# A change to a kernel

A Trainium2 kernel in raw Bass. Each change is traced through the code before it is run; then its result is given, and at the end why.

## The inputs

From the reference program:

~~~python
D_MODEL = 1024
BATCH = 1
SEQ = 1024
DEPTH = 1
D_MIX = D_MODEL
D_LRU = D_MIX // 2
LRU_BLOCKS = 8
LRU_BLOCK = D_LRU // LRU_BLOCKS
LRU_C = 8.0
CONV_W = 4
CONV_LEFT = 2
N_ATT_HEADS = 4
D_ATT = D_MIX - D_LRU
HEAD_DV = D_ATT // N_ATT_HEADS
HEAD_DK = HEAD_DV // 2
QK_W = N_ATT_HEADS * 2 * HEAD_DK
D_IN_PROJ = 2 * D_LRU + 2 * QK_W + D_ATT
SPLITS = [D_LRU, 2 * D_LRU, 2 * D_LRU + QK_W, 2 * D_LRU + 2 * QK_W]
N_BUCKETS = 32
MAX_DISTANCE = 128
Q_BLOCK = 128
N_EXPERTS = 16
EC_FACTOR = 2
D_FF_EXPERT = D_MODEL
EPS = 1e-6
D_PLE = 256
D_MIX_2 = 2 * D_MODEL
D_SSM = D_MIX_2 // 2
D_CONF = D_MIX_2 - D_SSM
SSM_HEAD_DIM = 64
SSM_HEADS = D_SSM // SSM_HEAD_DIM
SSM_GROUPS = 2
SSM_HPG = SSM_HEADS // SSM_GROUPS
SSM_STATE = 128
SSM_CONV_K = 4
CHUNK = 128
CONF_K = 31
LN_EPS = 1e-5
RMS_EPS = 1e-5
COLS = (D_SSM,
        D_SSM,
        SSM_GROUPS * SSM_STATE,
        SSM_GROUPS * SSM_STATE,
        SSM_HEADS,
        2 * D_CONF,
        D_CONF)
def setup_inputs(seed=0):
    out = dict(first_inputs(seed))
    for name, value in second_inputs(seed + 1).items():
        if name != "x":
            out[name + "_2"] = value
    return out
def setup_inputs(seed=0):
    import zlib
    import numpy as np
    out = dict(_drawn_inputs(seed))
    spreads = {}
    factors = {'lru_b_a': 2.707,
     'g_q': 8.0,
     'g_k': 8.0,
     'lambda_qk': 4.237,
     'g_attn_out': 6.791,
     'rel_bias': 4.001,
     'g_norm2': 3.363}
    for name, (base, spread) in spreads.items():
        noise = np.random.default_rng([zlib.crc32(name.encode()), seed]).standard_normal(out[name].shape)
        drawn = base * np.exp(spread * noise) if base else spread * noise
        out[name] = jnp.asarray(drawn.astype(out[name].dtype))
    for name, factor in factors.items():
        out[name] = (out[name] * factor).astype(out[name].dtype)
    return out
~~~

## The kernel

This version passes the check below. Parts that the changes do not touch are left out, as marked.

~~~python
import math
import numpy as np
import concourse.bass as bass
from concourse import mybir
from contextlib import ExitStack
F32 = mybir.dt.float32
F32R = mybir.dt.float32r
U32 = mybir.dt.uint32
ALU = mybir.AluOpType
ACT = mybir.ActivationFunctionType
AX = mybir.AxisListType
P = 128
D = 1024
S = 1024
KD = D // P
NT = S // P
HALF = 512
EPS = 1e-6
NLRU = 4
HEADS = 4
DK = 64
NB = 32
NEAR = 3 * P
BIAS_W = (NT - 1) * P + S
LAM_INIT = 0.8 - 0.6 * math.exp(0.0)
# ... lines 26 to 40 left out
def program(nc, A, one_hot, out):
    def dram(name, shape):
        return nc.dram_tensor(name, shape, F32, kind="Internal").ap()
    bias_rows = dram("bias_rows", (HEADS, P * HALF))
# ... lines 45 to 57 left out
    U_GATE1 = len(units)
# ... lines 59 to 84 left out
    with ctx:
# ... lines 86 to 88 left out
        def sem(name, kept=False):
            s = nc.alloc_semaphore(name=name)
            if not kept:
                first_block_sems.append(s)
            return s
# ... lines 94 to 99 left out
        def rounded(name, first, shape):
            return nc.alloc_sbuf_tensor_at(name, shape, F32R, offset=ARENA + first * 4096)
        ident = sb("ident", [P, P])
        ones = sb("ones", [P, P])
# ... lines 104 to 109 left out
        Q = ctx.enter_context(nc.psum_tensor("Q", [P, 8, HALF], F32))
        def tiles(first, count=1, width=1024):
            a = arena[:, first * 1024:first * 1024 + count * width]
            return a.rearrange("p (k n) -> p k n", k=count) if count > 1 else a
        def bank2(pair):
            return Q[:, 2 * pair:2 * pair + 2, :].rearrange("p a b -> p (a b)")
# ... lines 116 to 132 left out
        qk_gain = small_cols(2)
        lam_in = small_cols(4)
        lam_pr = small_cols(4)
        lam = small_cols(2)
# ... lines 137 to 141 left out
        eps_col = small_cols(1)
# ... lines 143 to 159 left out
        def v_link(ins):
            counts["v"] += 1
            ins.then_inc(v_done, 1)
            nc.vector.wait_ge(v_done, counts["v"])
# ... lines 164 to 167 left out
        def g_link(ins):
            counts["g"] += 1
            ins.then_inc(g_done, 1)
            nc.gpsimd.wait_ge(g_done, counts["g"])
        def log1p(link, out, e, s, s2):
            link(nc.vector.tensor_scalar_add(s, e, 2.0))
            link(nc.vector.reciprocal(s, s))
            link(nc.vector.tensor_tensor(s, s, e, ALU.mult))
            link(nc.vector.tensor_tensor(s2, s, s, ALU.mult))
            link(nc.vector.tensor_scalar(out, s2, 2.0 / 15, 2.0 / 13, ALU.mult, ALU.add))
# ... lines 178 to 207 left out
        def unit(pe, u):
            pe.wait_ge(w_ready[u % NU], unit_level(u))
            return ring[u % NU]
        def moe_slot(s):
            return W[:, s, :].rearrange("p (k n) -> p k n", k=4) if s < NU else tiles(26 + 4 * (s - NU), 4)
        x_sb = tiles(0, 8)
# ... lines 214 to 220 stand in the diff
        row_cols = tiles(14)[:, 0:3 * KD]
        mod_cols = tiles(14)[:, 3 * KD:5 * KD]
        c_in = sem("c_in")
        row_in = sem("row_in")
        mod_in = sem("mod_in")
        small_in = sem("small_in")
# ... lines 227 to 231 left out
        for i in range(6):
            used_at[U_GATE1 + i] = (mod_mm, 5 + i)
# ... lines 234 to 245 left out
        def bc_row(v, n):
            return v.rearrange("(o n) -> o n", o=1).broadcast_to((P, n))
        def mod_product(pe, w, bank):
            for k in range(KD // GROUPS):
                for g in range(GROUPS):
                    kg = KD // GROUPS * g + k
                    ins = nc.tensor.matmul(Q[P // 4 * g:P // 4 * g + P // 4, bank, :], c_bc[:, kg], w[:, kg],
                                           start=k == 0, stop=k == KD // GROUPS - 1)
            ins.then_inc(mod_mm, 1)
        def small_loads(queue):
# ... lines 256 to 258 left out
            for j in range(4):
                col(conv_w[:, NLRU * j:NLRU * j + NLRU], A["conv_w"][0, j, 0].rearrange("(m p) -> p m", p=P))
            col(conv_b, A["conv_b"][0].rearrange("(m p) -> p m", p=P))
# ... lines 262 to 273 left out
        with nc.Block() as block:
# ... lines 275 to 283 left out
            def _(act):
                act.dma_start(c_col, A["c"][0].rearrange("(k p) -> p k", p=P), allow_slow_non_contiguous=True).then_inc(c_in, 16)
                act.dma_start(row_stack[0:2 * KD], A["b_mod"][0, 0:2 * D].rearrange("(m p) -> m p", p=P)).then_inc(row_in, 16)
                act.dma_start(row_stack[2 * KD:], A["g_norm1"][0].rearrange("(m p) -> m p", p=P)).then_inc(row_in, 16)
# ... lines 288 to 304 left out
            def _(pool):
# ... lines 306 to 310 left out
                nc.gpsimd.memset(eps_col, EPS).then_inc(consts, 1)
# ... lines 312 to 317 left out
            def _(dve):
# ... lines 319 to 329 left out
                for t in range(NT):
# ... lines 331 to 333 left out
                    if t % 2:
                        dve.wait_ge(tr_mm, t)
                        nc.vector.tensor_copy(hT[:, :, P * (t - 1):P * t],
                                              bank2(0).rearrange("p (k n) -> p k n", k=KD)).then_inc(tr_even, 1)
# ... lines 338 to 376 left out
        qk = tiles(24, 8)
# ... lines 378 to 416 left out
        with nc.Block() as block:
            @block.sync
            def _(sync):
                sync.wait_ge(h_scaled, KD)
                for d in range(2):
                    for g, name in enumerate(("lru_w_a", "lru_w_x")):
                        for half in range(2):
                            src = A[name][0, d].rearrange("(b two) c n -> two c b n", two=2)[half]
                            sync.dma_start(gate_w[DK * half:DK * half + DK, 2 * d + g], src).then_inc(gate_in, 16)
# ... lines 426 to 487 left out
            def _(dve):
                def scaled(k):
                    nc.vector.tensor_scalar(h_whole[:, k], hT[:, k], mod_cols[:, KD + k:KD + k + 1],
                                            mod_cols[:, k:k + 1], ALU.mult, ALU.add).then_inc(h_scaled, 1)
# ... lines 492 to 495 left out
                def in_rest(f):
                    dve.wait_ge(in_high_ready, f + 1)
                    src, high, low = feature_parts(f) if f < FEATURES else v_parts(f - FEATURES)
                    nc.vector.tensor_tensor(low, src, high.bitcast(F32), ALU.subtract).then_inc(in_low_ready, 1)
                def copy_x(m):
                    dve.wait_ge(proj_mm, m + 1)
                    nc.vector.tensor_copy(x_lru[:, m, LEFT:LEFT + S], bank2(m)).then_inc(proj_v, 1)
# ... lines 503 to 515 left out
                def recurrence(j):
# ... lines 517 to 519 left out
                    nc.vector.scalar_tensor_tensor(t_r, t_r, 1.0, t_t, ALU.add, ALU.mult).then_inc(ratio_ready, 1)
# ... lines 521 to 576 left out
            def _(act):
                def h_first(k):
                    act.wait_ge(h_scaled, k + 1)
                    nc.scalar.activation(h1_high[:, k], h_whole[:, k], ACT.Copy).then_inc(h1_high_ready, 1)
                def in_first(f):
# ... lines 582 to 590 left out
                    nc.scalar.activation(high, src, ACT.Copy).then_inc(in_high_ready, 1)
                def evacuate(f):
                    n = feature_at(f)
                    act.wait_ge(proj_mm, n + 1)
                    if f < 8:
                        nc.scalar.activation(z_gelu[f - 4], bank2(n % 4), ACT.Gelu_apprx_tanh).then_inc(proj_s, 1)
                    else:
                        nc.scalar.activation(qk[:, f - 8], bank2(n % 4), ACT.Copy).then_inc(proj_s, 1)
                def gates(j):
# ... lines 600 to 602 left out
                    for g, dst in enumerate((t_r, t_i)):
# ... lines 604 to 606 left out
                        nc.scalar.activation(dst, bank2(n % 4), ACT.Sigmoid, bias=lru_b[:, b0:b0 + 1])\
# ... lines 608 to 610 left out
                    nc.scalar.activation(t_a, t_r, ACT.Exp, scale=c8[:, c0:c0 + 1])
                    nc.scalar.activation(t_t, t_r, ACT.Tanh, scale=c8n[:, c0:c0 + 1])
                    nc.scalar.activation(t_r, t_r, ACT.Exp, scale=c16[:, c0:c0 + 1]).then_inc(gates_ready, 1)
# ... lines 614 to 623 left out
                nc.scalar.activation(e_, e_, ACT.Exp, scale=-1.0).then_inc(lam_exp, 1)
                for f in (5, 6):
                    in_first(f)
                for j in range(STEPS):
# ... lines 628 to 631 left out
                    nc.scalar.activation(t_r, t_r, ACT.Sqrt).then_inc(root_ready, 1)
# ... lines 633 to 639 left out
        hot = tiles(6)[0:NB, 0:HALF]
        table_bc = tiles(7)[0:NB, 0:HEADS * P].rearrange("b (h p) -> b h p", h=HEADS)
        bias_near = [tiles(14 + h // 2)[:, HALF * (h % 2):HALF * (h % 2) + HALF] for h in range(HEADS)]
        bias_all = arena[:, 16 * 1024:16 * 1024 + HEADS * BIAS_W].rearrange("p (h n) -> p h n", h=HEADS)
        hot_in, table_ready = sem("hot_in"), sem("table_ready")
        near_mm, near_ready = sem("near_mm"), sem("near_ready")
# ... lines 646 to 654 stand in the diff
        def y_rest(dve, m):
# ... lines 656 to 662 stand in the diff
        part_ready = sem("part_ready")
        row_mm = sem("row_mm")
        mod_added = sem("mod_added")
        scale_made = sem("scale_made")
        def mod_half(u):
            return mod_rows[u - u % 2][:, HALF * (u % 2):HALF * (u % 2) + HALF]
        with nc.Block() as block:
# ... lines 670 to 687 stand in the diff
                    ins = nc.gpsimd.affine_select(out=a, in_=a, compare_op=ALU.is_equal, fill=0.0, base=base,
                                                  pattern=pattern, channel_multiplier=per_row)
                    ins.then_inc(masks, 1)
# ... lines 691 to 710 stand in the diff
                        pe.wait_ge(mod_added, i)
# ... lines 712 to 742 stand in the diff
                    act.wait_ge(mod_mm, 5 + i)
# ... lines 744 to 766 stand in the diff
                    m = mod_half(4 + i)
                    dve.wait_ge(row_mm, i + 1)
                    nc.vector.tensor_tensor(m, Q[:, 4, :], m, ALU.add).then_inc(mod_added, 1)
                for h in range(HEADS):
                    ins = nc.vector.tensor_copy(table_bc[:, h], table_h[0:NB, h:h + 1].broadcast_to((NB, P)))
                ins.then_inc(table_ready, 1)
                nc.vector.tensor_tensor(lam_pr[0:DK, 0:2], lam_in[0:DK].rearrange("p (a b) -> p a b", b=2)[:, :, 0],
                                        lam_in[0:DK].rearrange("p (a b) -> p a b", b=2)[:, :, 1],
# ... lines 775 to 807 stand in the diff
        score_mm = sem("score_mm")
        max_ready = sem("max_ready")
        exp_ready = sem("exp_ready")
        w_row = sem("w_row")
        wT_mm, wT_ready = sem("wT_mm"), sem("wT_ready")
        pv_mm, o_ready = sem("pv_mm"), sem("o_ready")
        v_att = sem("v_att")
        o_rows = tiles(24, HEADS).rearrange("p h (t n) -> p h t n", t=NT)
        o_square = tiles(23)[:, HALF:HALF + P]
        o_ssq, o_inv = (arena[:, 38 * 1024 + HEADS * NT * j:38 * 1024 + HEADS * NT * (j + 1)] for j in range(2))
        SPARE = (U_OUT + 2) % NU
        W1_EARLY = rounded("out_high1", 10, [P, KD // 2, HALF])
# ... lines 820 to 824 left out
        def out_first(act, n, k):
            act.wait_ge(w_ready[(U_OUT + n) % NU], unit_level(U_OUT + n))
            src, high, _ = out_parts(n, k)
            nc.scalar.activation(high, src, ACT.Copy).then_inc(out_high_ready, 1)
        def out_rest(dve, n, k):
            dve.wait_ge(out_high_ready, KD * n + k + 1)
            src, high, low = out_parts(n, k)
            nc.vector.tensor_tensor(low, src, high.bitcast(F32), ALU.subtract).then_inc(out_low_ready, 1)
        SPLIT_AT = 20
        with nc.Block() as block:
            @block.tensor
            def _(pe):
                def scores(i):
                    h, t = divmod(i, NT)
                    for j in range(2):
                        if i:
                            pe.wait_ge(max_ready, 2 * (i - 1) + j + 1)
                        rows = slice(DK * j, DK * j + DK)
                        for half in range(2):
                            ins = nc.tensor.matmul(Q[:, 2 * j + half, :], qk[rows, h, P * t:P * t + P],
                                                   qk[rows, 4 + h, HALF * half:HALF * half + HALF],
# ... lines 846 to 873 left out
            def _(dve):
                def maxima(i):
                    h, t = divmod(i, NT)
                    bias = bias_all[:, h, P * (NT - 1 - t):P * (NT - 1 - t) + S]
# ... lines 878 to 941 left out
        att_high, att_low = rounded("att_high", 28, [P, HEADS, S]), rounded("att_low", 24, [P, HEADS, S])
# ... lines 943 to 964 left out
                                                                         "aff_tr", "affT_ready"))
        top_ready, top_tr, top_kept = sem("top_ready"), sem("top_tr"), sem("top_kept")
        late_part = tiles(0)[:, 0:HALF]
        late_row = tiles(1)
        late_row_ready = sem("late_row_ready")
        uses(U_OUT, out_mm, NT, 2)
# ... lines 971 to 976 stand in the diff
                for t in range(NT):
                    sync.wait_ge(x2_ready, t + 1)
                    sync.dma_start(tokens_acc[P * t:P * t + P], x2[:, t]).then_inc(x2_stored, 16)
                    sync.wait_ge(h2_ready, t + 1)
                    sync.dma_start(ffn_in[P * t:P * t + P], h2[t % 4]).then_inc(h2_stored, 16)
# ... lines 982 to 988 left out
            def _(pe):
                def three(n, t, k):
                    bank, at = Q[:, (NT * n + t) % 4, :], slice(P * t, P * t + P)
# ... lines 992 to 1013 left out
                def turn(t):
# ... lines 1015 to 1017 left out
                    else:
                        pe.wait_ge(att_low_ready, HEADS)
# ... lines 1020 to 1068 left out
            def _(act):
                nc.scalar.activation(o_inv, o_ssq, ACT.Sqrt, bias=eps_col, scale=1.0 / P).then_inc(osq_ready, 1)
                for m in range(2, NLRU):
                    nc.scalar.activation(y_high[m][:], y_lru[:, m], ACT.Copy).then_inc(ylru_high_ready, 1)
# ... lines 1073 to 1091 left out
                nc.scalar.activation(aff_pair, aff_pair, ACT.Exp).then_inc(exped, 1)
                for i in range(2):
# ... lines 1094 to 1096 left out
                    nc.scalar.activation(late_part, Q[:, 0, :], ACT.Copy).then_inc(part_ready, 1)
# ... lines 1098 to 1101 left out
            def _(pool):
                for i in range(2):
                    m = mod_half(10 + i)
                    pool.wait_ge(late_row_ready, i + 1)
                    nc.gpsimd.tensor_tensor(m, m, late_row[:, HALF * i:HALF * i + HALF], ALU.add)
            @block.vector
            def _(dve):
                def add_mix(n, t):
                    i = NT * n + t
                    dve.wait_ge(out_mm, i + 1)
                    half = slice(HALF * n, HALF * n + HALF)
# ... lines 1113 to 1117 left out
                    ins = nc.vector.tensor_tensor(x2[:, t, half], x2[:, t, half], gated[i % 2], ALU.add)
# ... lines 1119 to 1123 left out
                def head_rest(h):
                    dve.wait_ge(att_high_ready, h + 1)
                    nc.vector.scalar_tensor_tensor(att_low[:, h], bank2(2 + h % 2), go_col,
                                                   att_high[:, h].bitcast(F32), ALU.mult, ALU.subtract)\
                        .then_inc(att_low_ready, 1)
                dve.wait_ge(osq_ready, 1)
                v_link(nc.vector.reciprocal(o_inv, o_inv))
# ... lines 1131 to 1136 left out
                head_rest(1)
                scale_head(3)
                head_rest(2)
                head_rest(3)
                for k in range(KD // 2):
                    out_rest(dve, 1, k)
# ... lines 1143 to 1150 stand in the diff
                    v_link(nc.vector.reciprocal(rstd[:, t:t + 1], rstd[:, t:t + 1]))
                    if t >= 4:
                        dve.wait_ge(h2_stored, 16 * (t - 3))
                        dve.wait_ge(h2_tr, t - 3)
                    v_link(nc.vector.scalar_tensor_tensor(h2[t % 4], x2[:, t], rstd[:, t:t + 1], SCALE2,
                                                          ALU.mult, ALU.mult))
                    nc.vector.tensor_tensor(h2[t % 4], h2[t % 4], SHIFT2, ALU.add).then_inc(h2_ready, 1)
# ... lines 1158 to 1162 left out
                nc.vector.tensor_tensor(aff, raw, top.broadcast_to((P, 2, HT, E)), ALU.subtract).then_inc(shifted, 1)
                dve.wait_ge(exped, 1)
                v_link(nc.vector.tensor_reduce(total, aff, AX.X, ALU.add))
                v_link(nc.vector.reciprocal(total, total))
# ... lines 1167 to 1180 left out
                v_link(nc.vector.tensor_tensor(best_f, top_f[0:E], late_f, ALU.subtract))
                v_link(nc.vector.tensor_tensor(best_f, best_f, early, ALU.mult))
                nc.vector.tensor_tensor(best_f, best_f, late_f, ALU.add).then_inc(top_ready, 1)
# ... lines 1184 to 1187 left out
        x_high, x_low = rounded("x_high", 4, [P, KD, P]), rounded("x_low", 5, [P, KD, P])
        h_high, h_low = rounded("h_high", 6, [P, KD, P]), rounded("h_low", 7, [P, KD, P])
        NB_C = 4
        w_high = [rounded(f"w_high{j}", f, [P, 2, D]) for j, f in enumerate((8, 10, 14, 16))]
        w_low = [rounded(f"w_low{j}", f, [P, 2, D]) for j, f in enumerate((18, 20, 22, 24))]
# ... lines 1193 to 1220 left out
        with nc.Block() as block:
# ... lines 1222 to 1296 left out
            def _(act):
                def rounded_turn(dst):
                    return nc.scalar.activation(dst[:], bank2(3).rearrange("p (k n) -> p k n", k=KD), ACT.Copy)
                def high(r, j):
# ... lines 1301 to 1304 left out
                    nc.scalar.activation(split_of(r, j)[0][:], chunk_src(r, j), ACT.Copy).then_inc(high_ready, 1)
                def silu(r, first=False):
# ... lines 1307 to 1309 left out
                    nc.scalar.activation(silu_a, bank2(0), ACT.Silu).then_inc(sa_ready, 1)
# ... lines 1311 to 1342 left out
            def _(dve):
                def low(r, j):
                    wh, wl = split_of(r, j)
                    dve.wait_ge(high_ready, nth(r, j) + 1)
                    nc.vector.tensor_tensor(wl[:], chunk_src(r, j), wh[:].bitcast(F32), ALU.subtract).then_inc(low_v, 1)
# ... lines 1348 to 1405 left out
            def _(pool):
# ... lines 1407 to 1412 left out
                def scatter(e):
# ... lines 1414 to 1416 left out
                    nc.gpsimd.indirect_dma_start(
                        out=tokens_acc, out_offset=bass.IndirectOffsetOnAxis(ap=idx[:, e:e + 1], axis=0),
                        in_=y_e, in_offset=None, compute_op=ALU.add).then_inc(y_added, 16)
# ... lines 1420 to 1446 left out
        with nc.Block() as block:
# ... lines 1448 to 1461 left out
            def _(act):
                act.dma_start(emb_g, bc_row(A["ln_emb_g_2"], D)).then_inc(vec_in, 16)
                act.dma_start(emb_b, bc_row(A["ln_emb_b_2"], D)).then_inc(vec_in, 16)
# ... lines 1465 to 1482 left out
                for t in range(NT):
                    act.wait_ge(emb_var, t + 1)
                    nc.scalar.activation(rstd[:, t:t + 1], mv[:, 1:2], ACT.Sqrt, bias=eps5_col).then_inc(emb_root, 1)
# ... lines 1486 to 1506 left out
            def _(dve):
                def low_part(t):
                    dve.wait_ge(emb_T, t + 1)
                    cols_t = slice(P * t, P * t + P)
                    nc.vector.tensor_tensor(hT_low[:, :, cols_t], bank2(t % 2).rearrange("p (k n) -> p k n", k=KD),
                                            hT_high[:, :, cols_t].bitcast(F32), ALU.subtract).then_inc(emb_T_low, 1)
                dve.wait_ge(vec_in, 32)
                for t in range(NT):
# ... lines 1515 to 1523 left out
                    nc.vector.scalar_tensor_tensor(xt[:, t], xt[:, t], rstd[:, t:t + 1], emb_b,
                                                   ALU.mult, ALU.add).then_inc(emb_ready, 1)
# ... lines 1526 to 1607 left out
        with nc.Block() as block:
# ... lines 1609 to 1671 left out
            def _(act):
# ... lines 1673 to 1676 left out
                def high_part(i):
# ... lines 1678 to 1683 left out
                    nc.scalar.activation(high, src, ACT.Copy).then_inc(split_high, 1)
                def squares():
                    act.wait_ge(in2_mm, place["mean", 0] + 1)
                    for k in range(KD):
# ... lines 1688 to 1690 left out
                        nc.scalar.activation(conf_sq[k % 2], conf[:, k], ACT.Square).then_inc(sq_ready2, 1)
                def conf_silu(k):
                    act.wait_ge(conf_scaled, k + 1)
                    nc.scalar.activation(conf[:, k], conf[:, k], ACT.Silu, bias=vecs[:, k, 38:39],
                                         scale=vecs[:, k, 37:38]).then_inc(conf_act, 1)
                nc.scalar.activation(dt_cols[:, 1:2], dt_cols[:, 1:2], ACT.Exp).then_inc(rate_ready, 1)
                for todo, what in act_list:
                    if todo == "high":
                        high_part(what)
                        if what == DT_AT + 3:
                            act.wait_ge(dt_folded, 16 * NT)
                            s_link(nc.scalar.activation(dt_e, dt_f, ACT.Abs))
                            nc.scalar.activation(dt_e, dt_e, ACT.Exp, scale=-1.0).then_inc(dt_exp, 1)
                        if what == DT_AT + 4:
                            act.wait_ge(seg_shift, 1)
                            nc.scalar.activation(dt_q, dt_q, ACT.Exp, scale=-1.0).then_inc(seg_e, 1)
# ... lines 1707 to 1755 left out
            def _(dve):
# ... lines 1757 to 1768 left out
                def gated_value(what):
# ... lines 1770 to 1772 left out
                    nc.vector.scalar_tensor_tensor(u_sb[:, m % U_HELD], bank2(n % 4), vecs[:, m, 40:41],
                                                   sig, ALU.add, ALU.mult).then_inc(in2_v, 1)
# ... lines 1775 to 1796 left out
                def low_part(i):
                    src, high, low = split_of2(i)
                    dve.wait_ge(split_high, i + 1)
                    nc.vector.tensor_tensor(low, src, high.bitcast(F32), ALU.subtract).then_inc(split_low, 1)
# ... lines 1801 to 1844 left out
                for k in range(KD):
                    nc.vector.scalar_tensor_tensor(conf[:, k], bank2(n % 4), -1.0 / D, conf[:, k],
                                                   ALU.mult, ALU.add).then_inc(centred, 1)
# ... lines 1848 to 1885 left out
        with nc.Block() as block:
# ... lines 1887 to 1958 left out
            def _(act):
                for i in range(STEPS):
                    c, g = divmod(i, 2)
                    if g == 0:
# ... lines 1963 to 1965 left out
                        nc.scalar.activation(turned[c % 2], Q[:, 2, 0:256], ACT.Copy).then_inc(turned_ready, 1)
# ... lines 1967 to 1975 left out
                    nc.scalar.activation(grown[i % 3], bank2(2), ACT.Exp).then_inc(grown_ready, 1)
                    act.wait_ge(relu_ready, i + 1)
                    nc.scalar.activation(decayed[i % 3], decayed[i % 3], ACT.Exp, scale=-1.0).then_inc(decay_ready, 1)
# ... lines 1979 to 1983 left out
            def _(dve):
# ... lines 1985 to 2033 left out
                def update(i):
                    c, g = divmod(i, 2)
                    if c < NT - 1:
# ... lines 2037 to 2041 left out
                        nc.vector.tensor_tensor(sg, sg, Q[:, 7, :], ALU.add).then_inc(state_ready, 1)
# ... lines 2043 to 2097 left out
        def root_2(act, t):
            act.wait_ge(var2, t + 1)
            nc.scalar.activation(rstd[:, t:t + 1], mv[:, 1:2], ACT.Sqrt, bias=eps5_col).then_inc(root2_, 1)
        with nc.Block() as block:
            @block.sync
            def _(sync):
# ... lines 2104 to 2106 left out
                for dst, v in ((b_out, A["b_out_2"][0]), (ln1_g, A["ln1_g_2"][0])):
                    sync.dma_start(dst, bc_row(v, D)).then_inc(rows_in, 16)
                send_units(sync, U_OUT2 + 2)
                rows_of = h_emb.rearrange("(t p) d -> p t d", p=P)
                sync.wait_ge(ysum_ready, 2)
                for t in (0, 4):
                    sync.dma_start(res[:, t:t + 3], rows_of[:, t:t + 3]).then_inc(res_in[0], 16)
                sync.wait_ge(ysum_mm, 1)
                for t in (3, 7):
                    sync.dma_start(res[:, t], rows_of[:, t]).then_inc(res_in[1], 16)
                sync.wait_ge(res_scaled, NT)
                sync.dma_start(ln1_b, bc_row(A["ln1_b_2"][0], D)).then_inc(ln1_b_in, 16)
                send_units(sync, U_OUT2 + 4)
                sync.dma_start(p_sb, A["p_2"][0, 0].rearrange("(t p) q -> p t q", p=P)).then_inc(p_in, 16)
                sync.dma_start(w_ple, A["w_ple_proj_2"][0].rearrange("(k p) n -> p k n", p=P)).then_inc(tail_in, 16)
                for dst, v in ((ln2_g, A["ln2_g_2"][0]), (ln2_b, A["ln2_b_2"][0])):
                    sync.dma_start(dst, bc_row(v, D)).then_inc(tail_in, 16)
# ... lines 2124 to 2129 left out
            def _(pool):
                for s in range(1, 6):
                    slot = home_of(U_OUT2 + s)
                    for k in range(KD):
                        src, low, high = ring[slot][:, k], ring_low[:, slot, k], unit_high[s % 2][:, k].bitcast(F32)
                        pool.wait_ge(unit_high_ready, KD * s + k + 1)
                        nc.gpsimd.tensor_tensor(low, src, high, ALU.subtract).then_inc(unit_low_ready, 1)
# ... lines 2137 to 2220 left out
            def _(act):
                def unit_high_part(s):
# ... lines 2223 to 2227 left out
                    if s in (2, 3):
                        for k in range(KD):
                            ins = nc.scalar.activation(ring[slot][:, k], ring[slot][:, k], ACT.Copy,
                                                       scale=vecs[:, k, 39:40])
# ... lines 2232 to 2245 left out
                for b in range(KD):
                    act.wait_ge(gated_y, b + 1)
                    nc.scalar.activation(z_sb[:, b], y_ssm[:, b], ACT.Square).then_inc(ysq_ready, 1)
# ... lines 2249 to 2256 left out
                for t in range(NT):
                    act.wait_ge(var1, t + 1)
                    nc.scalar.activation(rstd[:, t:t + 1], mv[:, 1:2], ACT.Sqrt, bias=eps5_col).then_inc(root1, 1)
# ... lines 2260 to 2265 left out
                for i in range(2 * NT):
                    if i == 2:
                        act.wait_ge(p_tr, 1)
                        for j in range(2):
                            nc.scalar.activation(pT[:, j], bank2(j), ACT.Copy).then_inc(pT_ready, 1)
# ... lines 2271 to 2280 left out
            def _(dve):
                def normed(t, g, b, var, root, ready):
                    norm_stats(t, res[:, t])
                    nc.vector.tensor_copy(mx[:, 0:1], mv[:, 0:1]).then_inc(var, 1)
                    dve.wait_ge(root, t + 1)
# ... lines 2286 to 2291 left out
                def first_low(k):
                    dve.wait_ge(unit_high_ready, k + 1)
                    slot = home_of(U_OUT2)
                    nc.vector.tensor_tensor(ring_low[:, slot, k], ring[slot][:, k], unit_high[0][:, k].bitcast(F32),
                                            ALU.subtract).then_inc(first_low_ready, 1)
# ... lines 2297 to 2310 left out
                def y_low_part(t):
                    dve.wait_ge(y_high_ready, t + 1)
                    nc.vector.tensor_tensor(y_low[:, :, tile_cols(t)], y_ssm[:, :, tile_cols(t)],
                                            y_high[:, :, tile_cols(t)].bitcast(F32), ALU.subtract).then_inc(y_low_ready, 1)
# ... lines 2315 to 2338 left out
                for s in range(2):
# ... lines 2340 to 2351 left out
                    if s == 0:
                        dve.wait_ge(yroot_ready, 1)
                        nc.vector.reciprocal(y_rs, y_rs).then_inc(y_scaled, 1)
                y_low_part(NT - 1)
                dve.wait_ge(y_scaled, 1)
                for i, (s, t) in enumerate(y_order):
                    half = slice(HALF * (s - 2), HALF * (s - 2) + HALF)
                    for g in range(2):
# ... lines 2360 to 2362 left out
                        nc.vector.scalar_tensor_tensor(res[:, t, half], Q[:, 4 + j % 4, :],
                                                       y_rs[:, NT * g + t:NT * g + t + 1], res[:, t, half],
                                                       ALU.mult, ALU.add).then_inc(res_part, 1)
# ... lines 2366 to 2412 left out
~~~

## The check

Each version is built for the chip and then run in the instruction-level simulator with its race detector on. The run must end, and the outputs must be finite and agree with the reference within bounds. A version can fail by a data race, a semaphore race, a deadlock, NaN or inf, wrong values, a read of memory that it has not written, or a refusal by the build. The simulator fills memory that was never written with NaN and refuses most reads of bytes that still belong to an earlier tile. The race detector takes semaphore waits and drains, with what follows from them, as order. Queue order serves between TensorE's matmuls and transposes, except in the row-tile case below; on another engine it does not order a compute instruction's write after an earlier compute instruction's read, whatever the distance. It also counts as data races, when nothing orders them, two engines on one PSUM bank and 32-partition quadrant, reads included; two matmuls from different row tiles of one tiling mode into one bank and quadrant; and two Pool instructions in which different Q7 cores both read or both write the same 16 partitions, the cores being counted from each operand's start partition. A wait on an engine's compute instruction covers its earlier compute instructions. Most reads of SBUF or PSUM bytes last written under another tensor's name are refused, padding included.

## Change 1, to the kernel above

~~~diff
--- before.py
+++ after.py
@@ -214,7 +214,7 @@
         hT = tiles(16, 8)
         GATE1, SHIFT2, SCALE2, GATE2 = (tiles(t) for t in (12, 32, 33, 13))
         mod_rows = {4: GATE1, 6: SHIFT2, 8: SCALE2, 10: GATE2}
-        gain2 = tiles(3)
+        gain2 = tiles(2)
         GROUPS = 4
         mod_part = [tiles(8), tiles(9)]
         row_stack = tiles(11)[0:3 * KD, 0:P]
@@ -646,9 +646,17 @@
         bias_sent, bias_in = sem("bias_sent"), sem("bias_in")
         lam_ready, lam_mm, lam_e = sem("lam_ready"), sem("lam_mm"), sem("lam_e")
         sq_ready, sum_mm, root_q, qk_normed = sem("sq_ready"), sem("sum_mm"), sem("root_q"), sem("qk_normed")
-        VECS = 2 * 8
-        qk_sum = tiles(5)[:, 0:8 * VECS].rearrange("p (b r) -> p b r", b=8)
-        qk_spread = tiles(4)[0:VECS].rearrange("r (b p) -> r b p", b=8)
+        VECS = 2 * HEADS
+        qk_sum = tiles(5)[:, 0:HEADS * VECS].rearrange("p (b r) -> p b r", b=HEADS)
+        spread_whole = tiles(4)[:, 0:HALF]
+        qk_spread = rounded("qk_spread", 4, [P, 2, HEADS, P])[:, 1]
+        qk_parts = rounded("qk_parts", 3, [P, S])
+        sum_bank = (6, 2)
+        def rows_of(g):
+            return slice(DK * g, DK * g + VECS)
+        def rest_of(g):
+            return slice(DK * g + 32, DK * g + 32 + VECS)
+        parts_high, parts_low, mask_ready = sem("parts_high"), sem("parts_low"), sem("mask_ready")
         y_high = [rounded(f"ylru_high{m}", t, [P, S]) for m, t in enumerate((6, 7, 8, 9))]
         y_low = rounded("ylru_low", 34, [P, NLRU, S])
         ylru_high_ready, ylru_low_ready = sem("ylru_high_ready"), sem("ylru_low_ready")
@@ -656,7 +664,7 @@
             dve.wait_ge(ylru_high_ready, m + 1)
             nc.vector.tensor_tensor(y_low[:, m], y_lru[:, m], y_high[m][:].bitcast(F32), ALU.subtract)\
                 .then_inc(ylru_low_ready, 1)
-        qk_rows = tiles(2)[0:VECS]
+        qk_rows = tiles(2)
         masks, rows_inv, spread_mm = sem("masks"), sem("rows_inv"), sem("spread_mm")
         part_sb = tiles(5)[:, HALF:]
         gain2_in = sem("gain2_in")
@@ -670,18 +678,9 @@
             @block.sync
             def _(sync):
                 sync.dma_start(hot, one_hot).then_inc(hot_in, 16)
-                sync.dma_start(gain2, bc_row(A["g_norm2"][0], D)).then_inc(gain2_in, 16)
                 for u in mod_rows:
                     sync.dma_start(mod_rows[u], bc_row(A["b_mod"][0, HALF * u:HALF * u + D], D)).then_inc(mod_in, 16)
-                for h in range(HEADS):
-                    sync.wait_ge(near_ready, h + 1)
-                    sync.dma_start(bias_rows[h].rearrange("(p n) -> p n", p=P), bias_near[h]).then_inc(bias_sent, 16)
-                sync.wait_ge(bias_sent, 16 * HEADS)
-                for h in range(HEADS):
-                    skewed = bias_rows[h, P:].rearrange("(p n) -> p n", n=HALF - 1)[:, 0:NEAR]
-                    sync.dma_start(bias_all[:, h, 6 * P:6 * P + NEAR], skewed).then_inc(bias_in, 16)
                 send_units(sync, U_GATE2)
-                sync.wait_ge(bias_in, 16 * HEADS)
             @block.gpsimd
             def _(pool):
                 def choose(a, base, pattern, per_row):
@@ -691,20 +690,24 @@
                     made.append(1)
                     pool.wait_ge(masks, len(made))
                 made = []
-                for a in (qk_sum, qk_spread):
-                    g_link(nc.gpsimd.memset(a, 1.0))
-                choose(qk_sum[0:DK], 0, [[-2, 8], [1, VECS]], 0)
-                choose(qk_sum[DK:P], -1, [[-2, 8], [1, VECS]], 0)
-                choose(qk_spread.rearrange("r b (two p) -> r b two p", two=2), 0, [[-2, 8], [-1, 2], [0, DK]], 1)
+                g_link(nc.gpsimd.memset(qk_sum, 1.0))
+                g_link(nc.gpsimd.memset(spread_whole, 1.0))
+                choose(qk_sum[0:DK], 0, [[-2, HEADS], [1, VECS]], 0)
+                choose(qk_sum[DK:P], -1, [[-2, HEADS], [1, VECS]], 0)
+                for g in range(4):
+                    choose(spread_whole[32 * g:32 * g + 32].rearrange("r (b two p) -> r b two p", b=HEADS, two=2), 0,
+                           [[-2, HEADS], [-1, 2], [0, DK]], 1)
+                nc.gpsimd.memset(qk_parts[:].bitcast(F32), 0.0).then_inc(masks, 1)
+                for h in range(HEADS):
+                    pool.wait_ge(near_ready, h + 1)
+                    pool.dma_start(bias_rows[h].rearrange("(p n) -> p n", p=P), bias_near[h]).then_inc(bias_sent, 16)
+                pool.wait_ge(bias_sent, 16 * HEADS)
+                for h in range(HEADS):
+                    skewed = bias_rows[h, P:].rearrange("(p n) -> p n", n=HALF - 1)[:, 0:NEAR]
+                    pool.dma_start(bias_all[:, h, 6 * P:6 * P + NEAR], skewed).then_inc(bias_in, 16)
+                pool.wait_ge(bias_in, 16 * HEADS)
             @block.tensor
             def _(pe):
-                pe.wait_ge(hot_in, 16)
-                pe.wait_ge(table_ready, 1)
-                for h in range(HEADS):
-                    nc.tensor.matmul(Q[:, h, :], table_bc[:, h], hot, start=True, stop=True).then_inc(near_mm, 1)
-                pe.wait_ge(lam_ready, 1)
-                nc.tensor.matmul(Q[:, 4, 0:2], ones[0:DK, :], lam_pr[0:DK, 0:2], start=True, stop=True)\
-                    .then_inc(lam_mm, 1)
                 def row_product(i):
                     pe.wait_ge(part_ready, i + 1)
                     if i:
@@ -712,31 +715,51 @@
                     else:
                         pe.wait_ge(lam_e, 1)
                     nc.tensor.matmul(Q[:, 4, :], group_row, part_sb, start=True, stop=True).then_inc(row_mm, 1)
-                pe.wait_ge(masks, 3)
+                def next_vector(i):
+                    row_product(i)
+                    if i < 5:
+                        mod_product(pe, unit(pe, U_GATE1 + i + 1), 5)
+                def sums(g):
+                    for b in range(HEADS):
+                        n = HEADS * g + b
+                        pe.wait_ge(sq_ready, n + 1)
+                        for half in range(2):
+                            ins = nc.tensor.matmul(Q[rows_of(g), sum_bank[g] + half, :], qk_sum[:, b],
+                                                   tiles(n % 2)[:, HALF * half:HALF * half + HALF],
+                                                   start=b == 0, stop=b == HEADS - 1)
+                        ins.then_inc(sum_mm, 1)
+                        if b % 2:
+                            next_vector(2 * g + b // 2)
+                def spread(g):
+                    pe.wait_ge(parts_low, g + 1)
+                    span = slice(DK * g, DK * g + 32 + VECS)
+                    for b in range(HEADS):
+                        n = HEADS * g + b
+                        if n >= 2:
+                            pe.wait_ge(qk_normed, n - 1)
+                        for half in range(2):
+                            ins = nc.tensor.matmul(Q[:, 6 * (n % 2) + half, :], qk_spread[span, b],
+                                                   qk_parts[span, HALF * half:HALF * half + HALF],
+                                                   start=True, stop=True)
+                        ins.then_inc(spread_mm, 1)
                 mod_product(pe, unit(pe, U_GATE1), 5)
-                for b in range(8):
-                    pe.wait_ge(sq_ready, b + 1)
-                    for half in range(2):
-                        ins = nc.tensor.matmul(Q[0:VECS, 6 + half, :], qk_sum[:, b],
-                                               tiles(b % 2)[:, HALF * half:HALF * half + HALF],
-                                               start=b == 0, stop=b == 7)
-                    ins.then_inc(sum_mm, 1)
-                    if b % 2:
-                        row_product(b // 2)
-                        mod_product(pe, unit(pe, U_GATE1 + b // 2 + 1), 5)
-                row_product(4)
-                mod_product(pe, unit(pe, U_GATE1 + 5), 5)
+                pe.wait_ge(lam_ready, 1)
+                nc.tensor.matmul(Q[:, 4, 0:2], ones[0:DK, :], lam_pr[0:DK, 0:2], start=True, stop=True)\
+                    .then_inc(lam_mm, 1)
+                pe.wait_ge(masks, 2)
+                sums(0)
+                pe.wait_ge(hot_in, 16)
+                pe.wait_ge(table_ready, 1)
+                for h in range(HEADS):
+                    nc.tensor.matmul(Q[:, h, :], table_bc[:, h], hot, start=True, stop=True).then_inc(near_mm, 1)
+                pe.wait_ge(near_ready, HEADS)
+                sums(1)
+                pe.wait_ge(masks, 7)
+                pe.wait_ge(mask_ready, 1)
+                spread(0)
+                next_vector(4)
                 row_product(5)
-                pe.wait_ge(mod_added, 6)
-                pe.wait_ge(near_ready, HEADS)
-                pe.wait_ge(rows_inv, 1)
-                for b in range(8):
-                    if b >= 4:
-                        pe.wait_ge(qk_normed, b - 3)
-                    for half in range(2):
-                        ins = nc.tensor.matmul(Q[:, 2 * (b % 4) + half, :], qk_spread[:, b],
-                                               qk_rows[:, HALF * half:HALF * half + HALF], start=True, stop=True)
-                    ins.then_inc(spread_mm, 1)
+                spread(1)
             @block.scalar
             def _(act):
                 def part(i):
@@ -744,23 +767,44 @@
                     if i:
                         act.wait_ge(row_mm, i)
                     nc.scalar.activation(part_sb, Q[:, 5, :], ACT.Copy).then_inc(part_ready, 1)
-                for b in range(8):
-                    if b >= 2:
-                        act.wait_ge(sum_mm, b - 1)
-                    nc.scalar.activation(tiles(b % 2), qk[:, b], ACT.Square).then_inc(sq_ready, 1)
-                    if b == 0:
-                        act.wait_ge(lam_mm, 1)
-                        nc.scalar.activation(lam_pr[:, 2:4], Q[:, 4, 0:2], ACT.Exp).then_inc(lam_e, 1)
-                    if b % 2:
-                        part(b // 2)
+                def square(n):
+                    if n >= 2:
+                        act.wait_ge(sum_mm, n - 1)
+                    nc.scalar.activation(tiles(n % 2), qk[:, n], ACT.Square).then_inc(sq_ready, 1)
+                def root(g):
+                    act.wait_ge(sum_mm, HEADS * (g + 1))
+                    nc.scalar.activation(qk_rows[rows_of(g)],
+                                         Q[rows_of(g), sum_bank[g]:sum_bank[g] + 2, :].rearrange("p a b -> p (a b)"),
+                                         ACT.Sqrt, bias=eps_col[rows_of(g)], scale=1.0 / DK).then_inc(root_q, 1)
+                def high_rows(g):
+                    act.wait_ge(rows_inv, g + 1)
+                    nc.scalar.activation(qk_parts[rows_of(g)], qk_rows[rows_of(g)], ACT.Copy).then_inc(parts_high, 1)
+                square(0)
+                square(1)
+                act.wait_ge(lam_mm, 1)
+                nc.scalar.activation(lam_pr[:, 2:4], Q[:, 4, 0:2], ACT.Exp).then_inc(lam_e, 1)
+                part(0)
+                square(2)
+                square(3)
+                act.wait_ge(masks, 6)
+                nc.scalar.activation(qk_spread, spread_whole.rearrange("r (b p) -> r b p", b=HEADS), ACT.Copy)\
+                    .then_inc(mask_ready, 1)
+                part(1)
+                root(0)
+                for n in range(HEADS, 2 * HEADS):
+                    square(n)
+                    if n == HEADS + 1:
+                        act.wait_ge(masks, 7)
+                        part(2)
+                part(3)
+                high_rows(0)
+                root(1)
                 act.wait_ge(near_mm, HEADS)
                 for m in range(2):
                     nc.scalar.activation(y_high[m][:], y_lru[:, m], ACT.Copy).then_inc(ylru_high_ready, 1)
-                act.wait_ge(sum_mm, 8)
-                nc.scalar.activation(qk_rows, bank2(3)[0:VECS], ACT.Sqrt, bias=eps_col[0:VECS], scale=1.0 / DK)\
-                    .then_inc(root_q, 1)
                 for i in (4, 5):
                     part(i)
+                high_rows(1)
             @block.vector
             def _(dve):
                 def added(i):
@@ -775,33 +819,46 @@
                                         ALU.mult).then_inc(lam_ready, 1)
                 nc.vector.tensor_scalar_mul(qk_gain[:, 0:1], qk_gain[:, 0:1], DK ** -0.5)
                 v_link(nc.vector.tensor_scalar_mul(go_col, go_col, 1.0 - LAM_INIT))
+                def invert(g):
+                    dve.wait_ge(root_q, g + 1)
+                    nc.vector.reciprocal(qk_rows[rows_of(g)], qk_rows[rows_of(g)]).then_inc(rows_inv, 1)
+                def low_rows(g):
+                    dve.wait_ge(parts_high, g + 1)
+                    nc.vector.tensor_tensor(qk_parts[rest_of(g)], qk_rows[rows_of(g)],
+                                            qk_parts[rows_of(g)].bitcast(F32), ALU.subtract).then_inc(parts_low, 1)
+                def norm(n):
+                    dve.wait_ge(spread_mm, n + 1)
+                    nc.vector.scalar_tensor_tensor(qk[:, n], qk[:, n], qk_gain[:, n // HEADS:n // HEADS + 1],
+                                                   bank2(3 * (n % 2)), ALU.mult, ALU.mult).then_inc(qk_normed, 1)
+                dve.wait_ge(lam_e, 1)
+                v_link(nc.vector.tensor_tensor(lam[:, 0:1], lam_pr[:, 2:3], lam_pr[:, 3:4], ALU.subtract))
+                v_link(nc.vector.tensor_scalar_add(lam[:, 0:1], lam[:, 0:1], LAM_INIT))
+                dve.wait_ge(mod_in, 4 * 16)
+                added(0)
+                added(1)
                 for h in range(HEADS):
                     dve.wait_ge(near_mm, h + 1)
                     nc.vector.tensor_copy(bias_near[h], Q[:, h, :]).then_inc(near_ready, 1)
+                invert(0)
+                added(2)
+                added(3)
+                low_rows(0)
                 dve.wait_ge(near_ready, HEADS)
                 for h in range(HEADS):
                     nc.vector.tensor_copy(bias_all[:, h, 0:6 * P], bias_near[h][:, 0:1].broadcast_to((P, 6 * P)))
                     nc.vector.tensor_copy(bias_all[:, h, 6 * P + NEAR:],
                                           bias_near[h][:, HALF - 1:HALF].broadcast_to((P, 6 * P)))
-                dve.wait_ge(lam_e, 1)
-                v_link(nc.vector.tensor_tensor(lam[:, 0:1], lam_pr[:, 2:3], lam_pr[:, 3:4], ALU.subtract))
-                v_link(nc.vector.tensor_scalar_add(lam[:, 0:1], lam[:, 0:1], LAM_INIT))
-                dve.wait_ge(mod_in, 4 * 16)
-                for i in range(4):
-                    added(i)
+                    if h == 1:
+                        invert(1)
+                for n in range(HEADS):
+                    norm(n)
+                added(4)
                 for m in range(2):
                     y_rest(dve, m)
-                dve.wait_ge(root_q, 1)
-                nc.vector.reciprocal(qk_rows, qk_rows).then_inc(rows_inv, 1)
-                for i in (4, 5):
-                    added(i)
-                dve.wait_ge(gain2_in, 16)
-                dve.wait_ge(mod_added, 6)
-                nc.vector.scalar_tensor_tensor(SCALE2, SCALE2, 1.0, gain2, ALU.add, ALU.mult).then_inc(scale_made, 1)
-                for b in range(8):
-                    dve.wait_ge(spread_mm, b + 1)
-                    nc.vector.scalar_tensor_tensor(qk[:, b], qk[:, b], qk_gain[:, b // 4:b // 4 + 1], bank2(b % 4),
-                                                   ALU.mult, ALU.mult).then_inc(qk_normed, 1)
+                low_rows(1)
+                added(5)
+                for n in range(HEADS, 2 * HEADS):
+                    norm(n)
         TURNS = HEADS * NT
         score = [[tiles(14), tiles(15)], [tiles(4), tiles(5)], [tiles(2), tiles(3)]]
         wT = [tiles(0).rearrange("p (k n) -> p k n", k=NT), tiles(1).rearrange("p (k n) -> p k n", k=NT)]
@@ -971,6 +1028,7 @@
         with nc.Block() as block:
             @block.sync
             def _(sync):
+                sync.dma_start(gain2, bc_row(A["g_norm2"][0], D)).then_inc(gain2_in, 16)
                 sync.dma_start(tiles(16, 8), A["x"][0].rearrange("(t p) d -> p t d", p=P)).then_inc(x_again, 16)
                 sync.dma_start(router_w[:], A["w_router"][0].rearrange("(k p) e -> p k e", p=P),
                                allow_slow_non_contiguous=True).then_inc(router_in, 16)
@@ -1143,8 +1201,11 @@
                 dve.wait_ge(x_again, 16)
                 for t in range(NT):
                     add_mix(0, t)
+                dve.wait_ge(gain2_in, 16)
+                nc.vector.scalar_tensor_tensor(SCALE2, SCALE2, 1.0, gain2, ALU.add, ALU.mult).then_inc(scale_made, 1)
                 for k in range(KD // 2, KD):
                     out_rest(dve, 1, k)
+                dve.wait_ge(scale_made, 1)
                 for t in range(NT):
                     add_mix(1, t)
                     dve.wait_ge(root2, t + 1)
~~~

### Trace

**Step 1. The diff in order.**
- `gain2` moves from tile 3 to tile 2.
- `VECS` falls from 16 to 8. `qk_sum` becomes [128,4,8]. `spread_whole` is the first half of tile 4 and `qk_spread` (F32R) the second half. `qk_parts` (F32R) is tile 3. `sum_bank` is (6,2). Three semaphores are new.
- `qk_rows` takes all partitions of tile 2.
- Sync loses the gain2 load and the bias round trip.
- Pool gains four spread masks, a `qk_parts` memset and the bias DMAs.
- PE, ACT and DVE are reordered into two groups, g=0 and g=1.
- The gain2 load and the SCALE2 product move to the output block.

**Step 2. Mask shapes.** `[[-2, HEADS], [1, VECS]]` with base 0 keeps r = 2b on partitions 0-63, and base -1 keeps r = 2b+1 on 64-127. So head b squares into rows 2b and 2b+1 of 8. The spread mask, per 32-partition group, keeps r - 2b - two = 0: rows 0-7 live, rows 8-31 zero. `spread_whole` is 512 wide = 4·2·64, which fits the pattern. Indices agree.

**Step 3. Is K=40 fed entirely with written data?** The span is 0..39 or 64..103. `qk_parts` rows 64g..+7 come from ACT (high) and 64g+32..+39 from DVE (low); the rest are zero from `nc.gpsimd.memset(qk_parts[:].bitcast(F32), 0.0)`. All three write under the name `qk_parts`. `qk_spread` is written by the ACT copy under its own name and only `[:,1]` is read; that is bytes 2048-4095 of tile 4, clear of `spread_whole`. The low rows meet the same mask as the high rows, so high + low is summed. Nothing unwritten is read.

**Step 4. Pool order.** Does any pair of Pool instructions with different core mapping overlap unordered? Both memsets go through `g_link`; each `choose` waits `masks` to `len(made)`. The choices starting at 32, 64 and 96 are therefore fenced. The `qk_parts` memset follows the wait at 6 and raises masks to 7. PE waits 2, then 7; ACT waits 6, then 7. One engine makes every increment, in order, so no wait can be met by the wrong ones.

**Step 5. Banks.**
- sums(0): banks 6,7, partitions 0-7. sums(1): banks 2,3, partitions 64-71. Near: banks 0-3. lam and rows: bank 4. mod: bank 5.
- sums(1) follows `pe.wait_ge(near_ready, HEADS)`, so DVE has finished with banks 2,3.
- spread n uses banks 0,1 or 6,7, and `bank2(3 * (n % 2))` gives the same pairs. n=0 needs the near copies finished (waited). n=1 overwrites what root(0) read; parts_low 1 follows parts_high, rows_inv and root_q.
- n=2 waits qk_normed 1, n=4 waits 3, n=7 waits 6: each is the norm two earlier, of the same pair.
- Row tiles 0 and 64 meet in one bank at n=2 and n=4. PE queue order would not serve, but qk_normed 3 means norm(2) ended after spread_mm 3. The same holds for n=3 and n=5.
- Accumulation: between b=0 and b=3, only banks 4 and 5 are written besides the open pair, so no `first_mm` clears a partial sum; the Trainium skill's PSUM page puts that clear at bank × quadrant.

**Step 6. Deadlock, run by hand.**
- PE: mod 0 (mod_mm 5), lam matmul, sums(0). ACT: squares 0,1; lam exp; part(0) needs mod_mm 5. DVE makes lam_ready before it waits lam_e.
- After b=1, row_product(0) needs part_ready 1 and lam_e; mod 1 follows. square(2) needs sum_mm 1.
- After b=3, row_product(1) needs part_ready 2 (masks 6, row_mm 1) and mod_added 1; DVE added(0) has no later dependency.
- Near matmuls, DVE copies and near_ready 4 follow. ACT root(0) needs sum_mm 4. part(2) needs mod_mm 7, issued in next_vector(1), and row_mm 2.
- next_vector(2) needs part_ready 3 and mod_added 2. DVE invert(0) needs root_q 1, given before square(4). part(3) needs row_mm 3.
- spread(0) needs parts_low 1: DVE invert(0), added(2), added(3), low_rows(0), while ACT reaches high_rows(0) after part(3). root(1) precedes invert(1).
- norm(0..3) need spread_mm 1..4; next_vector(4) needs part_ready 5 and mod_added 4. added(4) comes after norm(3). row_product(5) needs part_ready 6 (mod_mm 10, row_mm 5) and mod_added 5.
- ACT high_rows(1), DVE low_rows(1), spread(1), added(5), norm(4..7). The chain ends.

**Step 7. Same-engine and cross-engine reuse.** square(n) overwrites tile n%2 after sum_mm n-1, PE's read of square n-2. low_rows reads `qk_rows` after its own reciprocal, closed through rows_inv, ACT and parts_high. norm writes `qk[:, n]` after sq_ready, sums, root and spread_mm. spread(0) reads partitions 0-39 while group 1 writes 64-71 and 96-103: disjoint. The `part_sb` rewrite waits row_mm i. `qk_gain` is covered by the following `v_link`.

**Step 8. Legal operands.** low_rows has both SBUF inputs starting at 64g, one quadrant; only the output starts 32 higher. The norm has one PSUM input. K=40 starts at 0 or 64 and sums go to column start 64, both allowed positions. The F32 memset of an F32R tensor is the unusual operand; zero is exact in either format, and the Trainium skill does not say that such a producer is refused.

**Step 9. Bias DMAs on Pool.** Each send waits near_ready h+1; the readback waits the full bias_sent 64; Pool waits bias_in 64 before the block ends. `bias_rows[h, P:]` has 65408 = 128·511 elements. The DVE side fills write columns 0-767 and 1152 up, apart from 768-1151.

**Step 10. Moved SCALE2.** added(4) and added(5) finish in the earlier block. The product now waits gain2_in 16 and h2 follows `dve.wait_ge(scale_made, 1)`. Tile 2 held scores in the attention block, which ends before the load. Other tile 2 users in the output block are in lines left out; `late_part` and `late_row` are tiles 0 and 1. The removed mod_added 6 wait guarded only SCALE2 and PE's reuse of banks 4 and 5, which spread no longer touches.

**Step 11. Weighing.** No printed line gives a failure. The riskiest new access is spread(1) writing banks last written from another row tile, closed by `pe.wait_ge(qk_normed, n - 1)`. Left over are the F32R memset at build and unseen users of tiles 2 and 4. The forecast is a pass.

Verdict before the run: it passes the check (chance of passing: 77 in 100).

### Result

The version passed the check.

## Why change 1 passed

A near version deadlocked:

~~~text
DeadlockException: Deadlock detected!
simulate(): machine quiescent with 25 timeline(s) still parked — deadlock:
  core 0 I-2131: parked on SemWait { wait: SyncWait { sync_type: semaphore, id: 157, ant_name: Some("qk_normed"), wait_mode: sem_ge_imm, wait_value: Some(1), wait_reg: None }, receive_overhead_ns: 29 }
  core 0 I-2209: parked on SemWait { wait: SyncWait { sync_type: semaphore, id: 117, ant_name: Some("mod_mm"), wait_mode: sem_ge_imm, wait_value: Some(10), wait_reg: None }, receive_overhead_ns: 4 }
[cut]
~~~

From that version to this one:

~~~diff
--- before.py
+++ after.py
@@ -851,7 +851,7 @@
                     if h == 1:
                         invert(1)
-                added(4)
                 for n in range(HEADS):
                     norm(n)
+                added(4)
                 for m in range(2):
                     y_rest(dve, m)
~~~

The order between DVE and PE around group 0 is what the near version breaks. PE issues `spread(0)` and only then `next_vector(4)`, which holds `row_product(4)`, the source of row_mm 5. Inside `spread(0)`, n=2 runs `pe.wait_ge(qk_normed, n - 1)`, so it needs qk_normed 1 from `norm(0)`. DVE's `added(4)` runs `dve.wait_ge(row_mm, i + 1)`, so it needs row_mm 5. In this version `added(4)` stands after the loop of `norm(n)`. All four norms of group 0 can therefore release PE before DVE waits for the row product.

The near version put `added(4)` before that loop. DVE then needs row_mm 5, PE cannot issue it without qk_normed 1, and only the blocked DVE can give that. The message fits: one instruction is parked on qk_normed at 1, likely PE at n=2. Another is parked on mod_mm at 10, likely ACT in `part(5)`, whose increment comes from the `mod_product` in `next_vector(4)`. DVE's own wait is not in the printed part of the message. The rule comes from the code: both queues run in order, and each waits on a later item of the other.

The trace in hindsight. The forecast was right. Step 6 decides it: "added(4) comes after norm(3)", with next_vector(4) placed after spread(0), is the order that the near version breaks. Step 11 names the spread(1) bank reuse as riskiest instead; its closing wait is sound. The mask counts 2, 6 and 7, mod_mm 5 to 10, the K=40 spans, the bank pairs and 65408 = 128·511 all recount correctly. Step 10 rested partly on left-out lines for other users of tile 2, and step 8 left the F32 memset of an F32R tensor open. The pass settles both for the build and simulator; chip behaviour was not run.

To carry over. When a reordering interleaves two chains between the same two in-order queues, check for each wait that its producer does not stand behind a wait that needs a later instruction of the waiting queue.
